# Two-layer modulated backbone with state-space and pooling mixing and feed-forward blocks

A Trainium2 kernel in Tile, and a series of changes to it. Each change is traced through the code, then its result is given.

The kernel runs two layers, each with a modulated norm, a mixing stage (state-space scan, pooling and gated branches) and a feed-forward stage, over six row tiles of 128 tokens. Large products use `mm3`, which takes each operand as two `float32r` parts and accumulates three matmuls in PSUM. Weights and parameters arrive through `wp`, `q4p` and `big` tiles, whose tags share a fixed number of slots, while tables prepared for later use go through DRAM tiles such as `Kd` and `Ed`. Data dependencies and slot releases are tracked per tile, and `issue_after` adds further order on one engine. Background generators (`bg`, `mods`, `mq`) interleave modulation and state-space preparation with the main work.

## The inputs

The reference program's inputs, by name, type and shape:

~~~text
x: float32 [1, 512, 1024]
c: float32 [1, 1024]
ctx: float32 [1, 256, 1024]
c_ctx: float32 [1024]
w_mod: float32 [2, 1024, 6144]
b_mod: float32 [2, 6144]
norm_mix_pre: float32 [2, 1024]
norm_mix_post: float32 [2, 1024]
norm_ffn_pre: float32 [2, 1024]
norm_ffn_post: float32 [2, 1024]
w_in: float32 [2, 1024, 1280]
w_out: float32 [2, 1024, 1024]
sgu_w: float32 [2, 4, 128, 128]
sgu_b: float32 [2, 4, 128]
ssm_lam_re: float32 [2, 2, 32, 64]
ssm_lam_im: float32 [2, 2, 32, 64]
ssm_log_dt: float32 [2, 2, 32]
ssm_b_re: float32 [2, 2, 32, 64, 16]
ssm_b_im: float32 [2, 2, 32, 64, 16]
ssm_c_re: float32 [2, 2, 32, 16, 64]
ssm_c_im: float32 [2, 2, 32, 16, 64]
ssm_d: float32 [2, 32, 16]
glu_w: float32 [2, 512, 512]
glu_b: float32 [2, 512]
pool_w: float32 [2, 4, 64, 64]
pool_scale: float32 [2, 256]
ffn_w_gate: float32 [2, 1024, 2816]
ffn_w_up: float32 [2, 1024, 2816]
ffn_w_down: float32 [2, 2816, 1024]
~~~

## The kernel

This version passes the check below. Parts that the changes do not touch are left out, as marked.

~~~python
import math
from contextlib import ExitStack
from itertools import chain
import numpy as np
import concourse.bass as bass
import concourse.tile as tile
from concourse import mybir
from concourse._compat import with_exitstack
F32 = mybir.dt.float32
I32 = mybir.dt.int32
F32R = mybir.dt.float32r
AF = mybir.ActivationFunctionType
ALU = mybir.AluOpType
D = 1024
SEQ = 512
CTX = 256
DEPTH = 2
D_IN = 1280
D_FF = 2816
NF = D_FF // 128
G = 32
EPS = 1e-6
POOL_WINDOWS = (2, 4, 8, 16)
NCH = 96
NQ4 = 9
PRE_A = 3
FPB = 3
PI_DN = float(np.nextafter(np.float32(math.pi), np.float32(0)))
# ... lines 29 to 31 left out
SIN_SCALE = float(np.nextafter(np.float32(2 * math.pi), np.float32(0)))
MAGIC = float(1.5 * 2 ** 23)
MAGIC_EXP = MAGIC + 127.0
# ... lines 35 to 47 left out
    def win(n, w):
        t = np.arange(n)
        lo = np.clip(t - w // 2, 0, n)
        hi = np.clip(t - w // 2 + w, 0, n)
        m = np.zeros((n, n), np.float64)
        for i in range(n):
            m[i, lo[i]:hi[i]] = 1.0 / (hi[i] - lo[i])
        return m - np.eye(n)
# ... lines 56 to 75 left out
def tile_backbone(ctx, tc, A, out):
    nc = tc.nc
    V, S, GP, PE = nc.vector, nc.scalar, nc.gpsimd, nc.tensor
    dma = nc.sync.dma_start
    dmap = nc.gpsimd.dma_start
    PS = bass.MemoryType.PSUM
    cst = ctx.enter_context(tc.tile_pool(name="cst", bufs=1))
    big = ctx.enter_context(tc.tile_pool(name="big", bufs=5))
    wp = ctx.enter_context(tc.tile_pool(name="wp", bufs=2))
    q4p = ctx.enter_context(tc.tile_pool(name="q4p", bufs=NQ4))
    sp = ctx.enter_context(tc.tile_pool(name="sp", bufs=1))
    pp = ctx.enter_context(tc.tile_pool(name="pp", bufs=4, space=PS))
    dr = ctx.enter_context(tc.tile_pool(name="dr", bufs=1, space=bass.MemoryType.DRAM))
    cnt = [0]
    def nm(s):
        cnt[0] += 1
        return f"{s}_{cnt[0]}"
    def q4(shape, dt=F32, s="q4"):
        return q4p.tile(shape, dt, tag="q4", name=nm(s))
    def f4(shape, s):
        return q4p.tile(shape, F32, tag="f4", name=nm(s), bufs=2)
    def bigt(shape, dt, s="big"):
        return big.tile(shape, dt, tag="big", name=nm(s))
    def acc():
        return pp.tile([128, 512], F32, tag="acc", bufs=3, name=nm("acc"))
    def aux():
        return pp.tile([128, 512], F32, tag="aux", bufs=3, name=nm("aux"))
    def prt():
        return pp.tile([128, 512], F32, tag="pr", bufs=1, name=nm("pr"))
    def mdt():
        return pp.tile([128, 512], F32, tag="md", bufs=1, name=nm("md"))
    last_v = [None]
    last_s = [None]
    last_pe = [None]
    def split(raw, hi, lo):
        S.copy(hi, raw)
        last_v[0] = V.tensor_sub(lo, raw, hi)
    def wblock(src, shape, tags=("whi", "wlo")):
        raw = wp.tile(shape, F32, tag="raw", name=nm("raw"), bufs=2)
        dma(raw, src)
        hi, lo = [wp.tile(shape, F32R, tag=t, name=nm("w"), bufs=2) for t in tags]
        split(raw, hi, lo)
        return hi, lo
    def mm3(ps, lhi, llo, rhi, rlo, start, stop):
        PE.matmul(ps, lhi, rhi, start=start, stop=False, skip_group_check=True)
        PE.matmul(ps, lhi, rlo, start=False, stop=False, skip_group_check=True)
        return PE.matmul(ps, llo, rhi, start=False, stop=stop, skip_group_check=True)
    def mm(ps, lhsT, rhs, start=True, stop=True, **k):
        return PE.matmul(ps, lhsT, rhs, start=start, stop=stop, skip_group_check=True, **k)
    def bc(ap, shape):
        return ap.to_broadcast(shape)
    ident = cst.tile([128, 128], F32, name="ident")
    dma(ident, A["k_id"])
    cr = f4([128, 1024], "cr")
    rows, vrow = cr[0:16, 128:256], cr[0:60, 0:128]
    dma(rows[0:8], A["c"].rearrange("b (k p) -> (b k) p", p=128))
    dma(rows[8:16], A["c_ctx"].rearrange("(k p) -> k p", p=128))
    dmask = cst.tile([128, 16], F32, name="dmask")
    par01 = cst.tile([128, 2], F32, name="par01")
    mask01 = cst.tile([128, 1, NCH], F32, name="mask01")
    mhalf = cst.tile([128, 1], F32, name="mhalf")
    V.memset(mhalf, -0.5)
    hpi = cst.tile([128, 1], F32, name="hpi")
    V.memset(hpi, 0.5 * math.pi)
    jrow = cst.tile([128, 1, NCH], F32, name="jrow")
    csil = cst.tile([128, 46], F32, name="csil")
    V.memset(csil, 0.0)
    ps = aux()
    PE.transpose(ps[:, :16], rows, ident[:16, :16])
    S.activation(csil[:, 0:16:2], ps[:, 0:8], AF.Silu)
    S.activation(csil[:, 1:16:2], ps[:, 8:16], AF.Silu)
    warm = cst.tile([128, 1], F32, name="warm")
    GP.tensor_scalar(warm, mhalf, -1.0, EPS, op0=ALU.mult, op1=ALU.add)
    GP.tensor_tensor(warm, warm, mhalf, op=ALU.pow)
    vecT = cst.tile([128, 60], F32, name="vecT")
    vecD = cst.tile([64, 4], F32, name="vecD")
    cols = [cst.tile([128, 4, 2, 8], F32, name=f"cols{l}") for l in range(DEPTH)]
    def rsq(ss, n, scale, more=None):
        t = sp.tile([128, 4], F32, tag="rs1", name=nm("rs1"), bufs=4)
        r = sp.tile([128, 4], F32, tag="rs2", name=nm("rs2"), bufs=8)
        if more is not None:
            GP.tensor_tensor(t[:, :n], ss, more, op=ALU.add)
            ss = t[:, :n]
        GP.tensor_scalar(t[:, :n], ss, scale, EPS, op0=ALU.mult, op1=ALU.add)
        GP.tensor_tensor(r[:, :n], t[:, :n], bc(mhalf, [128, n]), op=ALU.pow)
        return r
    def first_mod_loads(res):
        big_ = bigt([128, 3, 8, 256], F32, "wmod")
        where = {(0, 0): "rawm", (0, 1): "raw", (1, 0): "whi", (1, 1): "wlo", (2, 0): 0, (2, 1): 1, (3, 0): 2,
                 (3, 1): "rawm"}
        for (j, m), w in where.items():
            c_ = slice(1024 * m + 256 * j, 1024 * m + 256 * j + 256)
            if isinstance(w, int):
                t = big_[:, w]
                dma(t, A["w_mod"][0, :, c_].rearrange("(t p) c -> p t c", p=128))
                res[j, m] = [t[:, k] for k in range(8)]
            else:
                res[j, m] = []
                for h in range(2):
                    t = wp.tile([128, 4, 256], F32, tag=w, name=nm("wm"), bufs=2)
                    dma(t, A["w_mod"][0, 512 * h:512 * h + 512, c_].rearrange("(t p) c -> p t c", p=128))
                    res[j, m] += [t[:, k] for k in range(4)]
            if (j, m) == (0, 1):
                yield
    def first_mod_sums(j, w, ps):
        for k in range(8):
            for m in range(2):
                for hf in range(2):
                    c0 = 64 * m + 32 * hf
                    mm(ps[c0:c0 + 32, 128 * j:128 * j + 128], csil[:, 2 * k:2 * k + 32],
                       w[j, m][k][:, 128 * hf:128 * hf + 128], start=k == 0, stop=k == 7, tile_position=(0, c0))
    def first_mod(j, ps):
        M = sp.tile([128, 256], F32, tag="M", name=nm("M"), bufs=1)[:, 0:128]
        V.tensor_add(M, ps[:, 128 * j:128 * j + 128], fbias[:, j])
        ps = acc()
        mm(ps[:, :8], M, ident.rearrange("p (q z) -> p q z", z=32)[:, :, 0:2])
        pv = ps[:, :8].rearrange("p (m h r) -> p m r h", h=2, m=2)
        ks = slice(2 * j, 2 * j + 2)
        V.tensor_copy(cols[0][:, 1, :, ks], pv[:, 0])
        V.scalar_tensor_tensor(cols[0][:, 0, :, ks], pv[:, 1], 1.0,
                               bc(vecT[:, ks][:, None, :], [128, 2, 2]), op0=ALU.add, op1=ALU.mult)
    def bias_rows(l, m, lanes):
        M = sp.tile([128, 256], F32, tag="M", name=nm("M"), bufs=1)
        GP.memset(M, 0.0)
        for r in range(lanes):
            dmap(M[r:128:32, :], A["b_mod"][l, m * 1024:(m + 1) * 1024].rearrange("(j c) -> j c", j=4))
        return M
    def mod_rows(l, m, res):
        ps = mdt()
        for k in range(0, 8, 2):
            raw = [wp.tile([128, 1024], F32, name=nm("wm"), tag="rawm", bufs=2) for _ in range(2)]
            for kk in range(2):
                dmap(raw[kk], A["w_mod"][l, (k + kk) * 128:(k + kk + 1) * 128, m * 1024:(m + 1) * 1024])
            if k == 2:
                M = bias_rows(l, m, 2)
            for kk in (1, 0):
                for j in range(4):
                    mm(ps[32 * j:32 * j + 32, :256], csil[:, 2 * (k + kk):2 * (k + kk) + 32],
                       raw[kk][:, 256 * j:256 * j + 256], start=k == 0 and kk == 1, stop=k == 6 and kk == 0,
                       tile_position=(0, 32 * j))
            yield
        V.tensor_add(M, ps[:, :256], M)
        res.append(M)
    osel = cst.tile([128, 64], F32, name="osel")
    V.memset(osel, 0.0)
    V.memset(osel[:, 31:32], 1.0)
    def mod_rows_v(l, m, res, lanes):
        accs = [q4([128, 1024], s="macc") for _ in range(lanes)]
        for k in range(8):
            raw = wp.tile([128, 1024], F32, name=nm("wm"), tag="rawm", bufs=2)
            dmap(raw, A["w_mod"][l, k * 128:(k + 1) * 128, m * 1024:(m + 1) * 1024])
            for r in range(lanes):
                c_ = csil[:, 2 * k + r:2 * k + r + 1]
                if k == 0:
                    V.tensor_scalar(accs[r], raw, c_, None, op0=ALU.mult)
                else:
                    V.scalar_tensor_tensor(accs[r], raw, c_, accs[r], op0=ALU.mult, op1=ALU.add)
            yield
        M = bias_rows(l, m, lanes)
# ... lines 235 to 239 left out
        V.tensor_add(M, ps[:, :256], M)
        res.append(M)
    def mod_cols(l, m, q, npcol, lanes=None):
        res = []
        yield from mod_rows(l, m, res) if lanes is None else mod_rows_v(l, m, res, lanes)
        M = res[0]
        ps = mdt()
        for h in range(2):
            PE.transpose(ps[:, 128 * h:128 * h + 128], M[:, 128 * h:128 * h + 128], ident)
        pv = ps[:, :256].rearrange("p (h j r) -> p h j r", h=2, j=4)
        for r in range(2):
            o = cols[l][:, q, r, :].rearrange("p (j h) -> p h j", h=2)
# ... lines 252 to 259 left out
    def mod_G(l, m, lanes=None):
        res = []
        yield from mod_rows(l, m, res) if lanes is None else mod_rows_v(l, m, res, lanes)
        g_ = dr.tile([2, 4, 256], F32, name=nm("gd"))
        for r in range(2):
            dmap(g_[r], res[0][r:128:32, :])
        gd[l, m] = g_
        yield
    def load_G(l, m, lanes):
        nb = q4([128, 1024], s="nb")
        w = A["norm_mix_post" if m == 2 else "norm_ffn_post"]
        dma(nb, w[l:l + 1, :].to_broadcast([128, 1024]))
        Gs = {}
        for r in lanes:
            Gs[r] = q4([128, 1024], s="G")
            dma(Gs[r], gd[l, m][r:r + 1].rearrange("r j c -> r (j c)").to_broadcast([128, 1024]))
            V.tensor_mul(Gs[r], Gs[r], nb)
        return Gs
    def drain(g):
        for _ in g:
            pass
    def sumsq(x, junk):
        ss = sp.tile([128, 4], F32, tag="ss", name=nm("ss"), bufs=8)
        S.activation(junk, x, AF.Square, accum_out=ss[:, 0:1])
        return ss[:, 0:1]
    def norm_tile(x, dg, junk):
        ss = sumsq(x, junk)
        r = rsq(ss, 1, 1.0 / D)
        S.activation(dg, ident, AF.Copy, scale=r[:, 0:1])
    def to_hT(l, sub, pr, xs, dg, hhi, hlo, k2s=range(4), pair=None):
        lane = 1 if pr == 0 else 0
        for k2 in k2s:
            ps = (mdt if k2 % 2 else prt)() if pair is None else acc()
            for kk in range(2):
                for i in range(2):
                    k = 2 * k2 + kk
                    mm(ps[:, 256 * kk + 128 * i:256 * kk + 128 * i + 128],
                       xs[i][:, 128 * k:128 * k + 128], dg[i])
            if pair is not None:
                h32 = pair[(3 * k2 + pr) % 2]
                for kk in range(2):
                    k = 2 * k2 + kk
                    last_s[0] = S.activation(h32[:, kk], ps[:, 256 * kk:256 * kk + 256], AF.Identity,
                                             scale=cols[l][:, 2 * sub, lane, k:k + 1],
                                             bias=cols[l][:, 2 * sub + 1, lane, k:k + 1])
                o = (slice(None), slice(2 * k2, 2 * k2 + 2), slice(256 * pr, 256 * pr + 256))
                V.tensor_copy(hhi[o], h32)
                last_v[0] = V.tensor_sub(hlo[o], h32, hhi[o])
                continue
            for kk in range(2):
                k = 2 * k2 + kk
                h32 = sp.tile([128, 384], F32, tag="h32", name=nm("h32"), bufs=2)[:, 0:256]
                S.activation(h32, ps[:, 256 * kk:256 * kk + 256], AF.Identity,
                             scale=cols[l][:, 2 * sub, lane, k:k + 1],
                             bias=cols[l][:, 2 * sub + 1, lane, k:k + 1])
                o = (slice(None), k, slice(256 * pr, 256 * pr + 256))
                V.tensor_copy(hhi[o], h32)
                V.tensor_sub(hlo[o], h32, hhi[o])
    xd = {}
    ssm = {}
    def ssm_params():
        ldt = sp.tile([128, 5], F32, tag="ldt", name="ldt")
# ... lines 322 to 327 left out
        W = q4([128, 14, 64], s="pwork")
        R = q4([128, 6, 64], s="pres")
        def expo(x, t, h, sc):
            V.tensor_scalar(t, x, 1.0 / math.log(2.0), MAGIC_EXP, op0=ALU.mult, op1=ALU.add)
            V.tensor_scalar(sc.bitcast(I32), t.bitcast(I32), 23, None, op0=ALU.logical_shift_left)
            V.tensor_scalar(t, t, MAGIC_EXP, None, op0=ALU.subtract)
            V.scalar_tensor_tensor(x, t, -LN2_HI, x, op0=ALU.mult, op1=ALU.add)
            V.scalar_tensor_tensor(x, t, -LN2_LO, x, op0=ALU.mult, op1=ALU.add)
            V.tensor_scalar(h, x, 1.0 / 5040, None, op0=ALU.mult)
            for m in (720, 120, 24, 6, 2, 1):
                V.scalar_tensor_tensor(h, h, 1.0 / m, x, op0=ALU.add, op1=ALU.mult)
            V.tensor_mul(h, h, sc)
# ... lines 340 to 366 left out
        V.tensor_mul(sh, sh, sh)
        ssm["mark"] = V.tensor_scalar(cr, sh, -2.0, 1.0, op0=ALU.mult, op1=ALU.add)
        l1r, qr, l1i, qi = R[:, 0], R[:, 1], R[:, 2], R[:, 3]
        V.tensor_mul(l1r, ea, cr)
        V.tensor_mul(l1i, ea, sr)
        m1r = W[:, 10]
        V.tensor_mul(m1r, E1, cr)
        V.scalar_tensor_tensor(m1r, sh, -2.0, m1r, op0=ALU.mult, op1=ALU.add)
        inv, t2 = W[:, 11], W[:, 3]
        V.tensor_mul(inv, lre, lre)
# ... lines 377 to 387 left out
        PT = cst.tile([128, 8, 2, G], F32, name="PT")
        for b0, b1, dst in ((0, 4, slice(0, 8, 2)), (4, 6, slice(1, 8, 6))):
            ps = aux()
            for i in range(b0, b1):
                dup = q4([128, 2, 64], s="dup")
                V.tensor_copy(dup, R[:, i:i + 1, :].to_broadcast([128, 2, 64]))
                PE.transpose(ps[:, 128 * (i - b0):128 * (i - b0) + 128],
                             dup.rearrange("p a b -> p (a b)"), ident)
            pv = ps[:, :128 * (b1 - b0)].rearrange("p (i l k g) -> p i l k g", l=2, k=2, g=G)
            for kd in range(2):
                for l in range(2):
                    V.tensor_copy(PT[64 * kd:64 * kd + 64, dst, l, :],
                                  pv[64 * kd:64 * kd + 64, :, l, kd, :])
        V.tensor_scalar(PT[:, 3:6:2], PT[:, 4:7:2], -1.0, None, op0=ALU.mult)
        PW = cst.tile([128, 6, 2, G], F32, name="PW")
        tt = W[:, 0:4].rearrange("p (a l) (g) -> p a l g", a=2)[:, :, :, 0:G]
        def csq(o, a_):
            V.tensor_mul(tt[:, 0], a_[0], a_[0])
            V.tensor_mul(tt[:, 1], a_[1], a_[1])
            V.tensor_mul(o[1], a_[0], a_[1])
            V.tensor_sub(o[0], tt[:, 0], tt[:, 1])
            V.tensor_add(o[1], o[1], o[1])
# ... lines 410 to 412 left out
        lam = {1: (PT[:, 0], PT[:, 3:5]), 2: (PW[:, 0], PW[:, 2:4]), 4: (PW[:, 1], PW[:, 4:6])}
        ssm["lamc"] = {m: (p[0], p[1][:, ::-1]) for m, p in lam.items()}
        r8 = PT[:, 7]
        for _ in range(3):
            V.tensor_mul(r8, r8, r8)
        ssm["lam"], ssm["q"], ssm["turn"], ssm["r8"] = lam, (PT[:, 2], PT[:, 5:7]), PT[:, 1], r8
        yield
    def cmul(o, a_, b_, t):
        shape = list(o.shape)
        V.tensor_tensor(t, a_, b_[0].unsqueeze(1).unsqueeze(3).broadcast_to(shape), op=ALU.mult)
        V.tensor_tensor(o, a_[:, ::-1], b_[1].unsqueeze(3).broadcast_to(shape), op=ALU.mult)
        V.tensor_add(o, o, t)
    Ed, Fd, Kd, Td = {}, {}, {}, {}
    def dvec(l, blk, r0, nr):
        if r0 == 0:
            return vecT[:nr, 52 + 4 * l + blk:53 + 4 * l + blk]
        return vecD[:nr, blk:blk + 1]
    def prep_load(l):
        Br, Cr = q4([128, 2, 512], s="Br"), q4([128, 2, 4, 2, 64], s="Cr")
        for i, s_ in enumerate(("re", "im")):
            for k in range(2):
                dma(Br[64 * k:64 * k + 64, i].rearrange("p (g h) -> p g h", h=16),
                    A[f"ssm_b_{s_}"][l, k].rearrange("g p h -> p g h"))
                dma(Cr[:, i, :, k, :], A[f"ssm_c_{s_}"][l, k].rearrange("(b g) h p -> (g h) b p", b=4))
        return Br, Cr
    def prep_load_C(l):
        Cr = q4([128, 2, 4, 2, 64], s="Cr")
        for i, s_ in enumerate(("re", "im")):
            for k in range(2):
                dma(Cr[:, i, :, k, :], A[f"ssm_c_{s_}"][l, k].rearrange("(b g) h p -> (g h) b p", b=4))
        return Cr
    def prep_load_rows(l, raw):
        for i, s_ in enumerate(("re", "im")):
            dma(raw[32 * i:32 * i + 32], A[f"ssm_b_{s_}"][l].rearrange("k g a b -> g k (a b)"))
        return raw
    def rows_turned(raw, dst):
        v = raw.rearrange("q k (p h) -> q h k p", h=16)
        for hb in range(2):
            ps = aux()
            for h in range(8):
                PE.transpose(ps[:, 64 * h:64 * h + 64], v[:, 8 * hb + h], ident[0:64, 0:64])
            pv = ps.rearrange("p (h i g) -> p i g h", h=8, i=2)
            S.copy(dst[:, :, :, 8 * hb:8 * hb + 8], pv)
    def ssm_prep(l, Br, Cr, bufs=None):
# ... lines 457 to 461 left out
        def par(pair, gs):
            return pair[0][:, l, gs], pair[1][:, :, l, gs]
# ... lines 464 to 475 left out
        def tmps(n):
            return tmp[:, :, :ng, :n]
        def last_step(T, p):
            for g in range(ng):
                src, dst = T[:, :, g, 0:4, :], T[:, :, g, 4:8, :]
                pr_, ni_, pi_ = [q[:, l, g0 + g:g0 + g + 1] for q in (p[0], p[1][:, 0], p[1][:, 1])]
                t_ = tmp[:, :, g, :]
                S.activation(t_.rearrange("p i (m h) -> p i m h", h=16), src, AF.Copy, scale=pr_)
                for i, c_ in ((0, ni_), (1, pi_)):
                    V.scalar_tensor_tensor(dst[:, i].rearrange("p m h -> p (m h)"),
                                           src[:, 1 - i].rearrange("p m h -> p (m h)"), c_, t_[:, i],
                                           op0=ALU.mult, op1=ALU.add)
        def sl(T, a_, b_):
            return T[:, :, :, a_:b_, :].rearrange("p i g m h -> p i g (m h)")
        def buf(n, s_):
            t = q4([128, 2, 4, 8, 16], s=s_) if bufs is None else bufs[:, 2 * n:2 * n + 2]
            if bufs is None:
                return t
            return t.rearrange("p i (g m h) -> p i g m h", g=8, m=8)
        for g0 in range(0, G, ng):
# ... lines 496 to 499 left out
            for b4 in range(ng // 4):
# ... lines 501 to 510 left out
                T_ = dr.tile([128, 2 * 4 * NCH], F32, name=nm("Td"))
# ... lines 512 to 514 left out
            X = buf(0, "X")
# ... lines 516 to 525 left out
            XF = buf(1, "XF")
            for i in range(2):
                S.copy(XF[0:64, i], X[0:64, i, :, ::-1, :])
            for b4 in range(ng // 4):
                Et = q4([128, 8, 2, 64], s="Et")
                for k, T in ((0, XF), (1, X)):
                    rows = slice(64 * k, 64 * k + 64)
                    ps = prt() if l else aux()
                    for i in range(2):
                        for gg in range(4):
                            o = 64 * (2 * gg + i)
                            PE.transpose(ps[:, o:o + 64],
                                         T[rows, i, 4 * b4 + gg].rearrange("p m h -> p (m h)"),
                                         ident[rows, rows])
                    S.copy(Et[:, :, k], ps.rearrange("p (a q) -> p a q", q=64))
                E_ = dr.tile([128, 1024], F32, name=nm("Ed"))
                Ed[l, g0 // 4 + b4] = E_
                inst = dmap(E_, Et.rearrange("p a k q -> p (a k q)"))
                ssm.setdefault("late", inst)
            yield
            Y = buf(2, "Y")
# ... lines 547 to 554 left out
            if g0 % 8 == 0:
                Fd[l, blk] = dr.tile([128, 2, 8, 128], F32, name=nm("Fd"))
                Kd[l, blk] = dr.tile([8, 16, 240], F32, name=nm("Kd"))
            gl = slice(g0 % 8, g0 % 8 + ng)
            for i in range(2):
                S.copy(XF[64:128, i], Y[64:128, i, :, ::-1, :])
            for rows, T in ((slice(0, 64), Y), (slice(64, 128), XF)):
                dmap(Fd[l, blk][rows, :, gl], T[rows].rearrange("p i g m h -> p i g (m h)"))
            yield
            kl = q4([128, 2, 240], s="klag")
            nr = 16 * ng
            for half in range(2):
                ps = prt()
                n = (128, 112)[half]
                pv = ps[:, :2 * n].rearrange("p (g c) -> p g c", g=2)
                jobs = []
                for i in range(2):
                    for j in range(ng // 2):
                        c0 = 16 * g0 + 32 * j
                        lh, jr, g2 = bb[:, i, c0:c0 + 32], slice(32 * j, 32 * j + 32), slice(2 * j, 2 * j + 2)
                        if half == 0:
                            jobs.append((2 * i, pv[jr, :, 0:16], lh, Cb[:, i, g2, :], i == 0, False, (0, 32 * j)))
                            jobs.append((2 * i + 1, pv[jr, :, 16:128], lh[0:64],
                                         Y[0:64, i, g2, 0:7, :].rearrange("p g m h -> p g (m h)"),
                                         False, i == 1, (0, 32 * j)))
                        else:
                            jobs.append((i, pv[jr], lh[64:128],
                                         XF[64:128, i, g2, 1:8, :].rearrange("p g m h -> p g (m h)"),
                                         i == 0, i == 1, (64, 32 * j)))
                jobs.sort(key=lambda job: job[0])
                for _, o_, l_, r_, st, en, tp in jobs:
                    mm(o_, l_, r_, start=st, stop=en, tile_position=tp)
                o = slice(112, 240) if half == 0 else slice(0, 112)
                S.activation(kl[:nr, 0, o], pv[:nr, 0], AF.Copy, scale=par01[:nr, 0:1])
                V.scalar_tensor_tensor(kl[:nr, 1, o], pv[:nr, 1], par01[:nr, 1:2], kl[:nr, 0, o],
                                       op0=ALU.mult, op1=ALU.add)
            r0 = 16 * (g0 % 8)
            V.scalar_tensor_tensor(kl[:nr, 1, 112:128], dmask[:nr], dvec(l, blk, r0, nr), kl[:nr, 1, 112:128],
                                   op0=ALU.mult, op1=ALU.add)
            dmap(Kd[l, blk][gl].rearrange("g h x -> (g h) x"), kl[:nr, 1])
            yield
    def load_small(l):
        sm = q4([128, 6, 128], s="sm")
        wsT, pbd = sm[:, 0:4], sm[:, 4:6]
        raw = q4([128, 4, 128], s="sgu")
        dma(raw, A["sgu_w"][l].rearrange("h p q -> p h q"))
        ps = aux()
        for h in range(4):
            PE.transpose(ps[:, 128 * h:128 * h + 128], raw[:, h], ident)
        S.copy(wsT.rearrange("p h q -> p (h q)"), ps)
        V.memset(pbd, 0.0)
        for w in range(4):
            o = 64 * (w % 2)
            dma(pbd[o:o + 64, w // 2, o:o + 64], A["pool_w"][l, w])
        return wsT, pbd
    def mix_A(l, ps, i, wsT, mac, uv):
        vn, a_ = uv[:, 256:512], uv[:, 0:256]
        S.activation(uv, ps, AF.Gelu_apprx_tanh)
        bst = sp.tile([128, 4, 6], F32, tag="bst", name=nm("bst"), bufs=2)
        bag = sp.tile([128, 4, 2], F32, tag="bag", name=nm("bag"), bufs=2)
# ... lines 615 to 636 left out
    def pool_tail(l, m, n, o, pbd, mac):
        ps = prt()
        for pr in range(2):
            mm(ps[:, n * pr:n * pr + n], pbd[:, pr], m[:, n * pr:n * pr + n])
        for pr in range(2):
            sc = vecT[:, 40 + 2 * l + pr:41 + 2 * l + pr]
            p_ = ps[:, n * pr:n * pr + n]
            S.activation(mac[:, 0, 2 + pr, o], p_, AF.Identity, scale=sc)
            V.scalar_tensor_tensor(mac[:, 1, 2 + pr, o], p_, sc, mac[:, 0, 2 + pr, o],
                                   op0=ALU.mult, op1=ALU.subtract)
# ... lines 647 to 657 left out
    def mix_C_ctx(l, pzs, pbd, mac):
        q = f4([128, 1024], "cmixc")
        ps = prt()
        for kb in range(2):
# ... lines 662 to 664 left out
            for w in range(4):
                mm(ps[64 * (w % 2):64 * (w % 2) + 64, 256 * (w // 2):256 * (w // 2) + 256],
                   q[:, 256 * kb + 64 * w:256 * kb + 64 * w + 64], pc[:, w],
                   start=kb == 0 and w < 2, stop=kb == 1, tile_position=(0, 64 * (w % 2)))
        S.copy(q[:, 512:1024], ps)
        pool_tail(l, q[:, 512:1024], 256, slice(0, 256), pbd, mac)
    def load_ET(l, bt, Et, tab):
        dma(Et, Ed[l, bt])
        dma(tab, Td[l, bt])
        return Et.rearrange("p (g i q) -> p g i q", g=4, i=2), tab.rearrange("p (i g c) -> p i g c", i=2, g=4)
    def ssm_UV(l, bt, U, vt, ET=None):
        Et, tab = ET or load_ET(l, bt, q4([128, 1024], s="E"), q4([128, 768], s="tab"))
        for i in range(2):
            ps = aux()
            vv = ps[:, :4 * NCH].rearrange("p (g c) -> p g c", g=4)
            for g in range(4):
                last_pe[0] = mm(vv[:, g], Et[:, g, i], U[:, g])
            S.copy(vt[0:64, i], vv[0:64])
            S.copy(vt[64:128, i, :, 0:32], vv[64:128, :, 31::-1])
            S.copy(vt[64:128, i, :, 32:96], vv[64:128, :, 95:31:-1])
        return tab
    def ssm_FT(l, bt, Tw):
        blk, hb = bt // 2, bt % 2
        Ft = q4([128, 2, 4, 128], s="F")
        dma(Ft.rearrange("p i g c -> p i (g c)"), Fd[l, blk][:, :, 4 * hb:4 * hb + 4].rearrange("p i g c -> p i (g c)"))
        if hb == 0:
            T_ = q4([128, 8, 128], s="T")
            for s in range(8):
                dma(T_[16 * s:16 * s + 16], Kd[l, blk][:, :, 16 * (7 - s):16 * (7 - s) + 128]
                    .rearrange("g h c -> h g c"))
            Tw[0] = T_
        return Ft, Tw[0]
    def ssm_rot(l, bt, vt, tab, wk):
        T1, T2, T3, S_, dec = wk
        r8 = ssm["r8"][:, l, 4 * bt:4 * bt + 4]
        GP.tensor_tensor(dec, bc(mask01, [128, 4, NCH]), bc(r8[:, :, None], [128, 4, NCH]), op=ALU.mult)
        co, si = [tab[:, i:i + 1].to_broadcast([128, 2, 4, NCH]) for i in range(2)]
        V.tensor_mul(T1, vt, co)
        V.tensor_mul(T2, vt[:, ::-1], si)
# ... lines 704 to 706 left out
        for i in range(2):
            V.tensor_tensor_scan(fl(T1[:, i]), fl(dec), fl(T1[:, i]), 0.0, op0=ALU.mult, op1=ALU.add)
        c0 = 31 if l else 0
        if l == 0 and bt < 2:
            GP.memset(S_[0:64, :, :, 0:1], 0.0)
            GP.memset(S_[64:128, :, :, 31:32], 0.0)
        w = 95 - c0
        co, si = [tab[:, i:i + 1, :, c0:95].to_broadcast([128, 2, 4, w]) for i in range(2)]
        T1, T3, X = [t_[:, :, :, c0:95] for t_ in (T1, T3, vt)]
        V.tensor_mul(T3, T1, co)
        V.tensor_mul(X, T1[:, ::-1], si)
        V.tensor_sub(T3[:, 0], T3[:, 0], X[:, 0])
        V.tensor_add(T3[:, 1], T3[:, 1], X[:, 1])
        S.copy(S_[0:64, :, :, c0 + 1:96], T3[0:64])
        S.copy(S_[64:128, :, :, 95:31:-1], T3[64:128, :, :, 31 - c0:95 - c0])
        if c0 == 0:
            S.copy(S_[64:128, :, :, 30::-1], T3[64:128, :, :, 0:31])
    def ssm_y(l, bt, U, FT, S_, yst, g_):
        Ft, T_ = FT
        ps = aux()
        c0 = 32 if l else 0
        nc_ = 96 - c0
        pv = ps[:, :4 * nc_].rearrange("p (g c) -> p g c", g=4)
        for g in range(4):
            mm(pv[:, g], T_[:, 4 * (bt % 2) + g], U[:, g, c0:], start=True, stop=False)
            mm(pv[:, g], Ft[:, 0, g], S_[:, 0, g, c0:], start=False, stop=False)
            last_pe[0] = mm(pv[:, g], Ft[:, 1, g], S_[:, 1, g, c0:], start=False, stop=True)
        yt = yst[:, 0:4 * nc_]
        S.activation(yt, ps[:, :4 * nc_], AF.Gelu_apprx_tanh)
        yd = dr.tile([8, 16, 4, nc_], F32, name=nm("yd"))
        dma(yd.rearrange("t h g c -> (t h) (g c)"), yt)
        for g in range(4):
            p0 = 64 * (bt % 2) + 16 * g
            dma(g_[p0:p0 + 16, :, c0:], yd[:, :, g, :].rearrange("t h c -> h t c"))
    bg = []
    def bgstep(n):
        while bg and n > 0:
            try:
                next(bg[0])
                n -= 1
            except StopIteration:
                bg.pop(0)
    def mixing(l, hhi, hlo, small, filler):
# ... lines 750 to 760 left out
        def z_B(m):
# ... lines 762 to 768 left out
            zd = dr.tile([8, 16, 8, NCH], F32, name=nm("zd"))
# ... lines 770 to 774 left out
        for m in range(1 if lat_only else 4):
            z_B(m)
            if m == 0:
                ET = load_ET(l, 0, zslot[:, 3840:4864], zslot[:, 4864:5632])
# ... lines 779 to 821 left out
        def fills():
            if lat_only:
                yield from fill_A((2, 3))
                yield from fill_A((4, 5))
            else:
                yield from fill_A(range(3))
                yield from fill_A(range(3, 6))
            yield from fill_C()
# ... lines 830 to 838 left out
        def Ub(bt):
            return zU[:, bt // 2, 4 * (bt % 2):4 * (bt % 2) + 4]
        Tw = [None]
        tab = ssm_UV(l, 0, Ub(0), vts[0], ET)
        FT = ssm_FT(l, 0, Tw)
        def y_of(bt):
            ssm_y(l, bt, Ub(bt), FT, t768[3 + bt % 2], ysts[bt % 4], gr[bt // 2])
        for bt in range(8):
# ... lines 847 to 853 left out
            if bt >= 1:
                y_of(bt - 1)
                FT = ssm_FT(l, bt, Tw)
# ... lines 857 to 862 left out
        with tc.high_priority(offset=0):
            y_of(7)
            filler(100)
            gT = bigt([128, 2, 4, 768], F32R, "gT")
            c0 = 32 if lat_only else 0
            graw = [t_[:, :, c0:].rearrange("p t c -> p c t") for t_ in gr]
            for q in range(4):
                oh, ol = [gT[:, i, q, 8 * c0:].rearrange("p (c t) -> p c t", t=8) for i in range(2)]
                S.copy(oh, graw[q])
                V.tensor_sub(ol, graw[q], oh)
        next(op)
        mb = bigt([128, 2, 4, 768], F32R, "mb")
        tok0 = 256 if lat_only else 0
        nh = (768 - tok0) // 2
        glu = A["glu_w"][l].rearrange("(k p) c -> p k c", p=128)
        with tc.high_priority(offset=0):
            gw = [wblock(glu[:, :, 256 * mh:256 * mh + 256], [128, 4, 256]) for mh in range(2)]
            jobs = [(m, h) for m in range(4) for h in range(2)]
            for j0 in range(0, 8, 3):
                pss = {}
                for ks in (range(3), (3,)):
                    for m, h in jobs[j0:j0 + 3]:
                        if (m, h) not in pss:
                            pss[m, h] = aux()
                        hi, lo = gw[m // 2]
                        c_ = slice(128 * (m % 2), 128 * (m % 2) + 128)
                        o = slice(tok0 + nh * h, tok0 + nh * h + nh)
                        for k in ks:
                            mm3(pss[m, h][:, :nh], hi[:, k, c_], lo[:, k, c_], gT[:, 0, k, o], gT[:, 1, k, o],
                                k == 0, k == 3)
                for m, h in jobs[j0:j0 + 3]:
                    o = slice(tok0 + nh * h, tok0 + nh * h + nh)
                    cs = slice(nh // 8 * h, nh // 8 * h + nh // 8)
                    sg = q4([128, 512], s="sg")[:, :nh]
                    S.activation(sg, pss[m, h][:, :nh], AF.Sigmoid,
# ... lines 898 to 902 left out
        return op.send(mb)
    def square(src, ss, h):
        jk = f4([128, 512], "jk")
        S.activation(jk, src, AF.Square, accum_out=ss[:, h:h + 1])
    def residual(xt, u, ss):
        r = rsq(ss[:, 0:1], 1, 1.0 / D, more=ss[:, 1:2])
        V.scalar_tensor_tensor(xt, u, r[:, 0:1], xt, op0=ALU.mult, op1=ALU.add)
    def sums():
        t = sp.tile([128, 6, 2], F32, tag="sss", name=nm("ss"), bufs=2)
        return [t[:, i] for i in range(6)]
    def out_proj(l, mac, Gs):
# ... lines 914 to 919 left out
            def one(i, k, w):
                o = slice(128 * i, 128 * i + 128)
                t_, c_ = src[k]
                mm3(pss[i], t_[:, 0, c_, o], t_[:, 1, c_, o], w[0][:, k % 2], w[1][:, k % 2],
                    k == order[0], k == order[-1] + 1)
# ... lines 925 to 954 left out
        for rnd, h in ((tiles, 0), (tiles[:half], 1), (tiles[half:], 1)):
# ... lines 956 to 961 left out
            for i in rnd:
# ... lines 963 to 969 left out
                xo = dr.tile([128, 1024], F32, name=nm("xd"))
# ... lines 971 to 977 left out
    def ffn(l, h2, filler):
# ... lines 979 to 989 left out
        for pi, (f0, nf) in enumerate(parts):
# ... lines 991 to 1020 left out
            def block(f, h, tags=("whi", "wlo")):
                return wblock(wd[:, f0 + f:f0 + f + 2, 512 * h:512 * h + 512], [128, 2, 512], tags)
            def product(i, f, w, ps):
                o = slice(128 * i, 128 * i + 128)
                mm3(ps, act[0][:, f, o], act[1][:, f, o], w[0][:, f % 2], w[1][:, f % 2], f == 0, f == nf - 1)
            def run(rnd, h, pss):
                for f in range(0, nf, 2):
                    if not last:
                        filler("down")
                    w = block(f, h)
                    for ff in range(2):
                        for i in rnd:
                            product(i, f + ff, w, pss[i])
            def add(i, h, ps):
                d = mt[:, i, 512 * h:512 * h + 512]
                if pi == 0:
                    S.copy(d, ps)
                else:
                    V.tensor_add(d, d, ps)
# ... lines 1040 to 1046 left out
            for rnd, h in rounds:
# ... lines 1048 to 1058 left out
                for i in rnd:
# ... lines 1060 to 1064 left out
                    if last and h == 1:
                        xt = xts[i]
                        if lat_only:
                            r = rsq(sq[i][:, 0:1], 1, 1.0 / D, more=sq[i][:, 1:2])
                            for hf in range(2):
                                c_ = slice(512 * hf, 512 * hf + 512)
                                V.scalar_tensor_tensor(xt[:, c_], mt[:, i, c_], r[:, 0:1], xt[:, c_],
                                                       op0=ALU.mult, op1=ALU.add)
                                dma(out[0, 128 * (i - 2):128 * (i - 2) + 128, c_], xt[:, c_])
                            continue
                        residual(xt, mt[:, i], sq[i])
                        xo = dr.tile([128, 1024], F32, name=nm("xd"))
                        dmap(xo, xt)
                        xd[i] = xo
                        dg[i] = mt[:, i, 0:128]
# ... lines 1080 to 1088 left out
    er, ecb = q4([16, 1024], F32R, "er"), q4([128, 1024], s="ec")
    ect, fbias = ecb[:, 0:512], ecb[:, 512:1024].rearrange("p (j c) -> p j c", j=4)
    dmas = nc.scalar.dma_start
    dmas(cr[0:16, 256:776], A["k_er"])
    dmas(ect, A["k_ec"])
    dmas(jrow, A["k_j"][:, None, :])
    for n_, r0, w in (("norm_mix_pre", 0, 16), ("norm_ffn_pre", 16, 16), ("glu_b", 32, 8),
                      ("pool_scale", 40, 4), ("sgu_b", 44, 8), ("ssm_d", 52, 8)):
        a_ = A[n_]
        if n_ == "sgu_b":
            s_ = a_.rearrange("l h q -> (l h) q")
        elif n_ == "ssm_d":
            s_ = a_.rearrange("l (b g) h -> (l b) (g h)", b=4)
        else:
            s_ = a_.rearrange("l (k p) -> (l k) p", p=128)
        dmap(vrow[r0:r0 + w], s_)
    GP.memset(fbias, 0.0)
    for m in range(2):
        for hf in range(2):
            c0 = 64 * m + 32 * hf
            src = A["b_mod"][0:1, 1024 * m:1024 * m + 1024].rearrange("o (j h c) -> o h j c", j=4, h=2)[:, hf]
            dmap(fbias[c0:c0 + 2], src.to_broadcast([2, 4, 128]))
    for h in range(2):
        dma(xall[:, 2 + 2 * h:4 + 2 * h], A["x"][0, 256 * h:256 * h + 256].rearrange("(t p) c -> p t c", p=128))
    dma(xall[:, 0:2], A["ctx"][0].rearrange("(t p) c -> p t c", p=128))
    wm0 = {}
    loads = first_mod_loads(wm0)
    next(loads)
    pzb = bigt([128, 6, 1024], F32, "pz")
    brows = prep_load_rows(0, pzb[0:64, 4:6])
    drain(loads)
    BC0 = brows, prep_load_C(0)
    dma(dmask, A["k_dm"])
    dma(par01, A["k_par"])
    dma(mask01, A["k_m01"][:, None, :])
    next(params)
    ps = aux()
    V.tensor_copy(er[:, 0:512], cr[0:16, 256:768])
    V.tensor_copy(er[:, 512:1024].rearrange("p (r q) -> p r q", q=64),
                  cr[0:16, 768:776].unsqueeze(2).broadcast_to([16, 8, 64]))
    PE.transpose(ps[:, :60], vrow, ident[:60, :60])
    V.tensor_copy(vecT, ps[:, :60])
    PE.transpose(ps[0:64, 64:124], vrow[:, 64:128], ident[:60, :60])
    V.tensor_copy(vecD, ps[0:64, 120:124])
    dg = q4([128, 6, 128], s="dg")
    with tc.issue_after(ssm["mark"].ins):
        for i in range(6):
            if i >= 2:
# ... lines 1137 to 1141 left out
            norm_tile(xall[:, i], dg[:, i], f4([128, 1024], "jk"))
    bg.append(ssm_prep(0, *BC0, bufs=pzb))
    bgstep(6)
    hh = [bigt([128, 8, 768], F32R, "h") for _ in range(2)]
    with tc.high_priority(offset=600):
        fps = mdt()
        h32s = f4([128, 2, 2, 256], "h32s")
        for j in range(4):
            first_mod_sums(j, wm0, fps)
            first_mod(j, fps)
            for pr in range(3):
                to_hT(0, 0, pr, (xall[:, 2 * pr], xall[:, 2 * pr + 1]), (dg[:, 2 * pr], dg[:, 2 * pr + 1]), *hh, k2s=(j,),
                      pair=[h32s[:, 0], h32s[:, 1]])
    with tc.issue_after(last_v[0].ins), tc.issue_after(last_s[0].ins):
        bgstep(2)
    small = load_small(0)
    for i in range(6):
        if i < 2:
            xd[i] = A["ctx"][0, 128 * i:128 * i + 128, :]
            continue
        xd[i] = dr.tile([128, 1024], F32, name=nm("xd"))
        with tc.issue_after(ssm["late"].ins):
            dmap(xd[i], xall[:, i])
    bgstep(6)
    for l in range(DEPTH):
# ... lines 1167 to 1173 left out
        def mfill(n):
            if l == 0:
                for _ in range(n):
                    with tc.issue_after(last_pe[0].ins):
                        next(mods, None)
# ... lines 1179 to 1184 left out
        def filler(where):
            if l == 0:
                if where == "end":
                    bgstep(1000)
                    drain(mq)
                    return
                with tc.issue_after(last_v[0].ins):
                    bgstep(2)
                    for _ in range(2 if where == "down" else 1):
                        next(mq, None)
# ... lines 1195 to 1197 left out
_INS = ["x", "c", "ctx", "c_ctx", "w_mod", "b_mod", "norm_mix_pre", "norm_mix_post", "norm_ffn_pre",
# ... lines 1199 to 1201 left out
_OUTS = [((1, 512, 1024), "float32")]
def kernel(**inputs):
# ... lines 1204 to 1209 left out
    for name, a in named.items():
        arrays[f"in_{name}_dram"] = a
        args[name] = nc.dram_tensor(f"in_{name}_dram", a.shape, mybir.dt.from_np(a.dtype),
                                    kind="ExternalInput").ap()
    outs = []
    for i, (shape, dtype) in enumerate(_OUTS):
        dt = mybir.dt.from_np(np.dtype(dtype))
        outs.append(nc.dram_tensor(f"out_{i}_dram", shape, dt, kind="ExternalOutput").ap())
# ... lines 1218 to 1222 left out
~~~

## The check

Each version is built for the chip and then run in the instruction-level simulator with its race detector on. The run must end, and the outputs must be finite and agree with the reference within bounds. A version can fail by a data race (a PSUM bank conflict among them), a semaphore race, a deadlock, NaN or inf, wrong values, a read of memory that it has not written, or a refusal by the build. The simulator fills memory that was never written with NaN and refuses most reads of bytes that still belong to an earlier tile. Tile gives a tile its slot at its first write; tiles of one tag take their slots in the order in which the code first writes them, while other ready work may be reordered; a deadlock over slots is found when the kernel is built.

## Change 1, to the kernel above

~~~diff
--- before.py
+++ after.py
@@ -1092,6 +1092,8 @@
     dmas(cr[0:16, 256:776], A["k_er"])
     dmas(ect, A["k_ec"])
     dmas(jrow, A["k_j"][:, None, :])
+    for m in range(2):
+        dmas(cr[64 + 32 * m:65 + 32 * m, :], A["b_mod"][0:1, 1024 * m:1024 * m + 1024])
     for n_, r0, w in (("norm_mix_pre", 0, 16), ("norm_ffn_pre", 16, 16), ("glu_b", 32, 8),
                       ("pool_scale", 40, 4), ("sgu_b", 44, 8), ("ssm_d", 52, 8)):
         a_ = A[n_]
@@ -1101,13 +1103,11 @@
             s_ = a_.rearrange("l (b g) h -> (l b) (g h)", b=4)
         else:
             s_ = a_.rearrange("l (k p) -> (l k) p", p=128)
-        dmap(vrow[r0:r0 + w], s_)
-    GP.memset(fbias, 0.0)
-    for m in range(2):
-        for hf in range(2):
-            c0 = 64 * m + 32 * hf
-            src = A["b_mod"][0:1, 1024 * m:1024 * m + 1024].rearrange("o (j h c) -> o h j c", j=4, h=2)[:, hf]
-            dmap(fbias[c0:c0 + 2], src.to_broadcast([2, 4, 128]))
+        dmas(vrow[r0:r0 + w], s_)
+    dmas(dmask, A["k_dm"])
+    dmas(par01, A["k_par"])
+    dmas(mask01, A["k_m01"][:, None, :])
+    BC0 = prep_load(0)
     for h in range(2):
         dma(xall[:, 2 + 2 * h:4 + 2 * h], A["x"][0, 256 * h:256 * h + 256].rearrange("(t p) c -> p t c", p=128))
     dma(xall[:, 0:2], A["ctx"][0].rearrange("(t p) c -> p t c", p=128))
~~~

The change moves the small parameter loads to the scalar queue, loads two `b_mod` rows into `cr`, drops the memset and loads of `fbias`, and calls `prep_load(0)` ahead of the existing `BC0` assignment. Two things are to be checked: whether every `q4` tile written after the added `Br` and `Cr` can still get a slot, and whether `fbias` is written before `first_mod` reads it.

`prep_load` makes two tiles of tag `"q4"`, `Br` and `Cr`, from a pool of `NQ4 = 9` slots. In this call they are only loaded: `BC0 = brows, prep_load_C(0)` rebinds the name before the pair is handed on. A tile is released when its accessors are done, so both slots return once the loads land, and later `q4` tiles can take them.

`fbias` is a view of `ecb[:, 512:1024]`. `ecb` takes its slot through `dmas(ect, A["k_ec"])`, and `ect` is `ecb[:, 0:512]`, the other half. The upper half was written by `GP.memset(fbias, 0.0)` and `dmap(fbias[c0:c0 + 2], ...)`, and the diff deletes both. The added `b_mod` loads go to rows 64 and 96 of `cr`, a tile of tag `"f4"`.

`first_mod(0, fps)` then executes `V.tensor_add(M, ps[:, 128 * j:128 * j + 128], fbias[:, j])`, which reads columns 512 to 639 of `ecb` on 128 partitions. These bytes were not written in this tile. On a chip the add would take stale bytes as the bias.

Verdict: it reads memory that it has not written, or goes out of bounds.

Result: the version read memory that it had not written, or went out of bounds.

~~~text
RuntimeError: Attempt to read data for sbuf tensor ec_6_111 (id: 25) accessed memory that's uninitialized
~~~

## Change 2, to the kernel above

~~~diff
--- before.py
+++ after.py
@@ -173,7 +173,7 @@
                 res[j, m] = []
                 for h in range(2):
                     t = wp.tile([128, 4, 256], F32, tag=w, name=nm("wm"), bufs=2)
-                    dma(t, A["w_mod"][0, 512 * h:512 * h + 512, c_].rearrange("(t p) c -> p t c", p=128))
+                    ssm["wmod"] = dma(t, A["w_mod"][0, 512 * h:512 * h + 512, c_].rearrange("(t p) c -> p t c", p=128))
                     res[j, m] += [t[:, k] for k in range(4)]
             if (j, m) == (0, 1):
                 yield
@@ -391,8 +391,8 @@
             for i in range(b0, b1):
                 dup = q4([128, 2, 64], s="dup")
                 V.tensor_copy(dup, R[:, i:i + 1, :].to_broadcast([128, 2, 64]))
-                PE.transpose(ps[:, 128 * (i - b0):128 * (i - b0) + 128],
-                             dup.rearrange("p a b -> p (a b)"), ident)
+                ssm["turned"] = PE.transpose(ps[:, 128 * (i - b0):128 * (i - b0) + 128],
+                                             dup.rearrange("p a b -> p (a b)"), ident)
             pv = ps[:, :128 * (b1 - b0)].rearrange("p (i l k g) -> p i l k g", l=2, k=2, g=G)
             for kd in range(2):
                 for l in range(2):
@@ -563,35 +563,51 @@
             yield
             kl = q4([128, 2, 240], s="klag")
             nr = 16 * ng
+            both = ng == 4
+            if both:
+                ps = prt()
+            jobs = []
             for half in range(2):
-                ps = prt()
+                if not both:
+                    ps, jobs = prt(), []
                 n = (128, 112)[half]
+                q0 = 64 if both and half else 0
                 pv = ps[:, :2 * n].rearrange("p (g c) -> p g c", g=2)
-                jobs = []
                 for i in range(2):
                     for j in range(ng // 2):
                         c0 = 16 * g0 + 32 * j
-                        lh, jr, g2 = bb[:, i, c0:c0 + 32], slice(32 * j, 32 * j + 32), slice(2 * j, 2 * j + 2)
+                        lh, jr, g2 = bb[:, i, c0:c0 + 32], slice(q0 + 32 * j, q0 + 32 * j + 32), slice(2 * j, 2 * j + 2)
                         if half == 0:
                             jobs.append((2 * i, pv[jr, :, 0:16], lh, Cb[:, i, g2, :], i == 0, False, (0, 32 * j)))
                             jobs.append((2 * i + 1, pv[jr, :, 16:128], lh[0:64],
                                          Y[0:64, i, g2, 0:7, :].rearrange("p g m h -> p g (m h)"),
                                          False, i == 1, (0, 32 * j)))
                         else:
-                            jobs.append((i, pv[jr], lh[64:128],
+                            jobs.append((2 * i + 1, pv[jr], lh[64:128],
                                          XF[64:128, i, g2, 1:8, :].rearrange("p g m h -> p g (m h)"),
-                                         i == 0, i == 1, (64, 32 * j)))
+                                         i == 0, i == 1, (64, q0 + 32 * j)))
+                if both and not half:
+                    continue
                 jobs.sort(key=lambda job: job[0])
                 for _, o_, l_, r_, st, en, tp in jobs:
                     mm(o_, l_, r_, start=st, stop=en, tile_position=tp)
-                o = slice(112, 240) if half == 0 else slice(0, 112)
-                S.activation(kl[:nr, 0, o], pv[:nr, 0], AF.Copy, scale=par01[:nr, 0:1])
-                V.scalar_tensor_tensor(kl[:nr, 1, o], pv[:nr, 1], par01[:nr, 1:2], kl[:nr, 0, o],
-                                       op0=ALU.mult, op1=ALU.add)
+                for hf in range(2) if both else (half,):
+                    o = slice(112, 240) if hf == 0 else slice(0, 112)
+                    pr_ = slice(64 * hf, 64 * hf + 64) if both else slice(0, nr)
+                    w = (128, 112)[hf]
+                    pv = ps[:, :2 * w].rearrange("p (g c) -> p g c", g=2)
+                    S.activation(kl[pr_, 0, o], pv[pr_, 0], AF.Copy, scale=par01[pr_, 0:1])
+                    V.scalar_tensor_tensor(kl[pr_, 1, o], pv[pr_, 1], par01[pr_, 1:2], kl[pr_, 0, o],
+                                           op0=ALU.mult, op1=ALU.add)
             r0 = 16 * (g0 % 8)
             V.scalar_tensor_tensor(kl[:nr, 1, 112:128], dmask[:nr], dvec(l, blk, r0, nr), kl[:nr, 1, 112:128],
                                    op0=ALU.mult, op1=ALU.add)
-            dmap(Kd[l, blk][gl].rearrange("g h x -> (g h) x"), kl[:nr, 1])
+            Ko = Kd[l, blk][gl].rearrange("g h x -> (g h) x")
+            if both:
+                dmap(Ko[:, 112:240], kl[0:64, 1, 112:240])
+                dmap(Ko[:, 0:112], kl[64:128, 1, 0:112])
+            else:
+                dmap(Ko, kl[:nr, 1])
             yield
     def load_small(l):
         sm = q4([128, 6, 128], s="sm")
@@ -690,7 +706,7 @@
         if hb == 0:
             T_ = q4([128, 8, 128], s="T")
             for s in range(8):
-                dma(T_[16 * s:16 * s + 16], Kd[l, blk][:, :, 16 * (7 - s):16 * (7 - s) + 128]
+                dmap(T_[16 * s:16 * s + 16], Kd[l, blk][:, :, 16 * (7 - s):16 * (7 - s) + 128]
                     .rearrange("g h c -> h g c"))
             Tw[0] = T_
         return Ft, Tw[0]
@@ -1117,11 +1133,12 @@
     pzb = bigt([128, 6, 1024], F32, "pz")
     brows = prep_load_rows(0, pzb[0:64, 4:6])
     drain(loads)
-    BC0 = brows, prep_load_C(0)
-    dma(dmask, A["k_dm"])
-    dma(par01, A["k_par"])
-    dma(mask01, A["k_m01"][:, None, :])
     next(params)
+    with tc.issue_after(ssm["wmod"].ins):
+        BC0 = brows, prep_load_C(0)
+        dma(dmask, A["k_dm"])
+        dma(par01, A["k_par"])
+        dma(mask01, A["k_m01"][:, None, :])
     ps = aux()
     V.tensor_copy(er[:, 0:512], cr[0:16, 256:768])
     V.tensor_copy(er[:, 512:1024].rearrange("p (r q) -> p r q", q=64),
@@ -1147,7 +1164,10 @@
         fps = mdt()
         h32s = f4([128, 2, 2, 256], "h32s")
         for j in range(4):
-            first_mod_sums(j, wm0, fps)
+            with ExitStack() as st:
+                if j == 0:
+                    st.enter_context(tc.issue_after(ssm["turned"].ins))
+                first_mod_sums(j, wm0, fps)
             first_mod(j, fps)
             for pr in range(3):
                 to_hT(0, 0, pr, (xall[:, 2 * pr], xall[:, 2 * pr + 1]), (dg[:, 2 * pr], dg[:, 2 * pr + 1]), *hh, k2s=(j,),
~~~

The change puts both `klag` halves in one `prt()` tile when `ng == 4`, moves the `T_` loads to the gpsimd queue, and reorders the start-up loads with `issue_after`. Two things are to be checked: whether both halves' matmuls accumulate on their own partitions of `ps` and reach their own columns of `Kd`, and whether the edges on `ssm["wmod"]` and `ssm["turned"]` leave `q4` and `rawm` free of a cycle.

With `ng == 4`, half 0 writes partitions 0–63 (`q0 = 0`) and half 1 partitions 64–127 (`q0 = 64`) of one bank. In quadrants 0 and 1 the key-0 job starts and keys 1 to 3 do not; in quadrants 2 and 3 key 1 starts and key 3 adds. The Trainium skill (PSUM — Partial Sum Buffer) confines a starting matmul's clearing to the quadrants it writes, so neither half clears the other's bits. `(64, q0 + 32 * j)` matches operand rows 64–127 and the output's first partition. The stores fill `Ko[:, 112:240]` and `Ko[:, 0:112]`: 128 + 112 = 240 columns of 64 rows.

`ssm["wmod"]` ends as the second `(3, 1)` load. Its tag `rawm` has two slots, held by `(0, 0)` until `first_mod_sums(0, ...)` has read them. Those matmuls follow `ssm["turned"]`, the transpose of the sixth `dup`. `next(params)` precedes `prep_load_C(0)`, so each `dup` is first written before `Cr`. The order is `dup`, transpose, `first_mod_sums`, `rawm`, `ssm["wmod"]`, `Cr`, and no link points back.

Verdict: it passes the check.

Result: the version passed the check.

## Change 3, on top of change 2

~~~diff
--- before.py
+++ after.py
@@ -205,7 +205,7 @@
         for k in range(0, 8, 2):
             raw = [wp.tile([128, 1024], F32, name=nm("wm"), tag="rawm", bufs=2) for _ in range(2)]
             for kk in range(2):
-                dmap(raw[kk], A["w_mod"][l, (k + kk) * 128:(k + kk + 1) * 128, m * 1024:(m + 1) * 1024])
+                dma(raw[kk], A["w_mod"][l, (k + kk) * 128:(k + kk + 1) * 128, m * 1024:(m + 1) * 1024])
             if k == 2:
                 M = bias_rows(l, m, 2)
             for kk in (1, 0):
@@ -223,7 +223,7 @@
         accs = [q4([128, 1024], s="macc") for _ in range(lanes)]
         for k in range(8):
             raw = wp.tile([128, 1024], F32, name=nm("wm"), tag="rawm", bufs=2)
-            dmap(raw, A["w_mod"][l, k * 128:(k + 1) * 128, m * 1024:(m + 1) * 1024])
+            dma(raw, A["w_mod"][l, k * 128:(k + 1) * 128, m * 1024:(m + 1) * 1024])
             for r in range(lanes):
                 c_ = csil[:, 2 * k + r:2 * k + r + 1]
                 if k == 0:
@@ -706,7 +706,7 @@
         if hb == 0:
             T_ = q4([128, 8, 128], s="T")
             for s in range(8):
-                dmap(T_[16 * s:16 * s + 16], Kd[l, blk][:, :, 16 * (7 - s):16 * (7 - s) + 128]
+                dma(T_[16 * s:16 * s + 16], Kd[l, blk][:, :, 16 * (7 - s):16 * (7 - s) + 128]
                     .rearrange("g h c -> h g c"))
             Tw[0] = T_
         return Ft, Tw[0]
@@ -732,9 +732,9 @@
         V.tensor_mul(T3, T1, co)
         V.tensor_mul(X, T1[:, ::-1], si)
         V.tensor_sub(T3[:, 0], T3[:, 0], X[:, 0])
-        V.tensor_add(T3[:, 1], T3[:, 1], X[:, 1])
+        dv = V.tensor_add(T3[:, 1], T3[:, 1], X[:, 1])
         S.copy(S_[0:64, :, :, c0 + 1:96], T3[0:64])
-        S.copy(S_[64:128, :, :, 95:31:-1], T3[64:128, :, :, 31 - c0:95 - c0])
+        ssm["rot"] = [dv, S.copy(S_[64:128, :, :, 95:31:-1], T3[64:128, :, :, 31 - c0:95 - c0])]
         if c0 == 0:
             S.copy(S_[64:128, :, :, 30::-1], T3[64:128, :, :, 0:31])
     def ssm_y(l, bt, U, FT, S_, yst, g_):
@@ -884,8 +884,11 @@
             graw = [t_[:, :, c0:].rearrange("p t c -> p c t") for t_ in gr]
             for q in range(4):
                 oh, ol = [gT[:, i, q, 8 * c0:].rearrange("p (c t) -> p c t", t=8) for i in range(2)]
-                S.copy(oh, graw[q])
-                V.tensor_sub(ol, graw[q], oh)
+                with ExitStack() as st:
+                    for ins in ssm["rot"] if q == 2 else ():
+                        st.enter_context(tc.issue_after(ins.ins))
+                    S.copy(oh, graw[q])
+                    V.tensor_sub(ol, graw[q], oh)
         next(op)
         mb = bigt([128, 2, 4, 768], F32R, "mb")
         tok0 = 256 if lat_only else 0
@@ -1133,12 +1136,12 @@
     pzb = bigt([128, 6, 1024], F32, "pz")
     brows = prep_load_rows(0, pzb[0:64, 4:6])
     drain(loads)
-    next(params)
     with tc.issue_after(ssm["wmod"].ins):
         BC0 = brows, prep_load_C(0)
         dma(dmask, A["k_dm"])
         dma(par01, A["k_par"])
         dma(mask01, A["k_m01"][:, None, :])
+    next(params)
     ps = aux()
     V.tensor_copy(er[:, 0:512], cr[0:16, 256:768])
     V.tensor_copy(er[:, 512:1024].rearrange("p (r q) -> p r q", q=64),
@@ -1165,8 +1168,6 @@
         h32s = f4([128, 2, 2, 256], "h32s")
         for j in range(4):
             with ExitStack() as st:
-                if j == 0:
-                    st.enter_context(tc.issue_after(ssm["turned"].ins))
                 first_mod_sums(j, wm0, fps)
             first_mod(j, fps)
             for pr in range(3):
~~~

The change moves the `w_mod` and `T_` loads to the sync queue, queues part of the `gT` split behind `ssm["rot"]`, runs `next(params)` after the `BC0` loads, and drops the `ssm["turned"]` edge. Two things are to be checked: whether `first_mod_sums` can free the `rawm` slots without waiting for `Cr`, and whether `ssm["rot"]` names instructions that never wait on the `gT` split.

The two `rawm` slots go first to the two `(0, 0)` loads. `(3, 1)` needs both again, and its second load is `ssm["wmod"]`. The matmuls of `first_mod_sums(0, ...)` that return the slots read `csil` and the `w[0, m]` tiles, already loaded, and write `fps` of tag `"md"`. None of these operands is a `q4` tile. The matmuls therefore free `rawm`, `ssm["wmod"]` issues, `Cr` follows it, and `W`, `R` and `dup`, now after `Cr` in the order of first writes, come after it.

`ssm["rot"]` holds `dv`, the `V.tensor_add` into `T3`, and an `S.copy` from `T3` to `S_`. Their operands are `T3`, `X` and `S_`; the split reads `graw` and writes `gT`. When `q == 2` looks the list up, both instructions are already traced, so the edges run from later code to earlier: `V.tensor_sub` behind `dv`, `S.copy` behind `S.copy`. `gT` takes its slot at `q == 0`, which has no edge. The moved loads keep their tile dependencies, whichever queue issues them.

Verdict: it passes the check.

Result: the version passed the check.

## Change 4, on top of change 3

~~~diff
--- before.py
+++ after.py
@@ -205,7 +205,7 @@
         for k in range(0, 8, 2):
             raw = [wp.tile([128, 1024], F32, name=nm("wm"), tag="rawm", bufs=2) for _ in range(2)]
             for kk in range(2):
-                dma(raw[kk], A["w_mod"][l, (k + kk) * 128:(k + kk + 1) * 128, m * 1024:(m + 1) * 1024])
+                dmap(raw[kk], A["w_mod"][l, (k + kk) * 128:(k + kk + 1) * 128, m * 1024:(m + 1) * 1024])
             if k == 2:
                 M = bias_rows(l, m, 2)
             for kk in (1, 0):
@@ -223,7 +223,7 @@
         accs = [q4([128, 1024], s="macc") for _ in range(lanes)]
         for k in range(8):
             raw = wp.tile([128, 1024], F32, name=nm("wm"), tag="rawm", bufs=2)
-            dma(raw, A["w_mod"][l, k * 128:(k + 1) * 128, m * 1024:(m + 1) * 1024])
+            dmap(raw, A["w_mod"][l, k * 128:(k + 1) * 128, m * 1024:(m + 1) * 1024])
             for r in range(lanes):
                 c_ = csil[:, 2 * k + r:2 * k + r + 1]
                 if k == 0:
@@ -706,7 +706,7 @@
         if hb == 0:
             T_ = q4([128, 8, 128], s="T")
             for s in range(8):
-                dma(T_[16 * s:16 * s + 16], Kd[l, blk][:, :, 16 * (7 - s):16 * (7 - s) + 128]
+                dmap(T_[16 * s:16 * s + 16], Kd[l, blk][:, :, 16 * (7 - s):16 * (7 - s) + 128]
                     .rearrange("g h c -> h g c"))
             Tw[0] = T_
         return Ft, Tw[0]
@@ -1136,12 +1136,12 @@
     pzb = bigt([128, 6, 1024], F32, "pz")
     brows = prep_load_rows(0, pzb[0:64, 4:6])
     drain(loads)
+    next(params)
     with tc.issue_after(ssm["wmod"].ins):
         BC0 = brows, prep_load_C(0)
         dma(dmask, A["k_dm"])
         dma(par01, A["k_par"])
         dma(mask01, A["k_m01"][:, None, :])
-    next(params)
     ps = aux()
     V.tensor_copy(er[:, 0:512], cr[0:16, 256:768])
     V.tensor_copy(er[:, 512:1024].rearrange("p (r q) -> p r q", q=64),
@@ -1168,6 +1168,8 @@
         h32s = f4([128, 2, 2, 256], "h32s")
         for j in range(4):
             with ExitStack() as st:
+                if j == 0:
+                    st.enter_context(tc.issue_after(ssm["turned"].ins))
                 first_mod_sums(j, wm0, fps)
             first_mod(j, fps)
             for pr in range(3):
~~~

The change returns the `w_mod` and `T_` loads to the gpsimd queue, runs `next(params)` before the `BC0` loads, and restores the `ssm["turned"]` edge on the first `first_mod_sums`. Two things are to be checked: whether the transposes behind `ssm["turned"]` can run before `Cr` takes its `q4` slot, and whether each `T_` load waits until the `Kd` stores it reads have landed.

`next(params)` again stands above the `BC0` block, so the printed `q4` first writes run `ecb`, `W` and `R`, then six `dup`, then `Cr`. With nine slots, `ecb`, `W` and `R` leave six for the `dup` tiles, and each `dup` is released after its `PE.transpose`. `Cr` comes behind `ssm["wmod"]`, the second `(3, 1)` load, which waits for a `rawm` slot held by a `(0, 0)` tile. `first_mod_sums(0, ...)` frees that slot after `ssm["turned"]`, whose inputs are `dup` and `ident`. The transposes thus need nothing that follows `Cr`.

`Kd[l, blk]` is a DRAM tile, so its accesses are tracked like any other. Each `T_` load reads `Kd[l, blk][:, :, 16 * (7 - s):16 * (7 - s) + 128]`, which over `s` = 0 to 7 covers columns 0 to 239. The stores write columns 112–239 and 0–111 when `ng == 4`, or all 240 at once. The read-after-write edge makes the load wait for each overlapping store's completion semaphore. Sharing the gpsimd queue supplies no such order, and none is taken from it.

Verdict: it passes the check.

Result: the version passed the check.

## Change 5, on top of change 3

~~~diff
--- before.py
+++ after.py
@@ -205,7 +205,7 @@
         for k in range(0, 8, 2):
             raw = [wp.tile([128, 1024], F32, name=nm("wm"), tag="rawm", bufs=2) for _ in range(2)]
             for kk in range(2):
-                dma(raw[kk], A["w_mod"][l, (k + kk) * 128:(k + kk + 1) * 128, m * 1024:(m + 1) * 1024])
+                dmap(raw[kk], A["w_mod"][l, (k + kk) * 128:(k + kk + 1) * 128, m * 1024:(m + 1) * 1024])
             if k == 2:
                 M = bias_rows(l, m, 2)
             for kk in (1, 0):
@@ -223,7 +223,7 @@
         accs = [q4([128, 1024], s="macc") for _ in range(lanes)]
         for k in range(8):
             raw = wp.tile([128, 1024], F32, name=nm("wm"), tag="rawm", bufs=2)
-            dma(raw, A["w_mod"][l, k * 128:(k + 1) * 128, m * 1024:(m + 1) * 1024])
+            dmap(raw, A["w_mod"][l, k * 128:(k + 1) * 128, m * 1024:(m + 1) * 1024])
             for r in range(lanes):
                 c_ = csil[:, 2 * k + r:2 * k + r + 1]
                 if k == 0:
~~~

The change returns the `w_mod` loads in `mod_rows` and `mod_rows_v` to the gpsimd queue and leaves the rest as it was. Two things are to be checked: whether the readers of each `raw` can release its `rawm` slot without needing work queued behind the next load on gpsimd, and whether every reader of `raw` waits for its load to land.

`mod_rows` takes two `raw` tiles per step, both slots of `rawm`, and frees them with 2 × 4 = 8 matmuls. These read `csil` and `raw[kk]` and write `ps` from `mdt()`. At `k == 2`, `bias_rows` puts `GP.memset` and `dmap` on gpsimd, but its `M` is first read by `V.tensor_add(M, ps[:, :256], M)` after the last step, so none of these matmuls waits for it. In `mod_rows_v` the readers are `V.tensor_scalar` and `V.scalar_tensor_tensor` on `raw`, a `csil` column and `accs[r]`, which vector itself writes. While gpsimd holds the next load, tensor or vector can finish with the slots.

Each reader has a read-after-write edge to its load, so it waits for that load's completion. The Trainium skill (DMA: Bandwidth & Descriptors) states that a load from gpsimd gets +1 from all 16 engines, each after its own data, so the full 16 covers the `[128, 1024]` tile. The copy neither transposes nor accumulates, and gpsimd issues plain loads. The readers get complete rows, as they did from sync.

Verdict: it passes the check.

Result: the version passed the check.

## Change 6, on top of change 3

~~~diff
--- before.py
+++ after.py
@@ -205,7 +205,7 @@
         for k in range(0, 8, 2):
             raw = [wp.tile([128, 1024], F32, name=nm("wm"), tag="rawm", bufs=2) for _ in range(2)]
             for kk in range(2):
-                dma(raw[kk], A["w_mod"][l, (k + kk) * 128:(k + kk + 1) * 128, m * 1024:(m + 1) * 1024])
+                dmap(raw[kk], A["w_mod"][l, (k + kk) * 128:(k + kk + 1) * 128, m * 1024:(m + 1) * 1024])
             if k == 2:
                 M = bias_rows(l, m, 2)
             for kk in (1, 0):
@@ -223,7 +223,7 @@
         accs = [q4([128, 1024], s="macc") for _ in range(lanes)]
         for k in range(8):
             raw = wp.tile([128, 1024], F32, name=nm("wm"), tag="rawm", bufs=2)
-            dma(raw, A["w_mod"][l, k * 128:(k + 1) * 128, m * 1024:(m + 1) * 1024])
+            dmap(raw, A["w_mod"][l, k * 128:(k + 1) * 128, m * 1024:(m + 1) * 1024])
             for r in range(lanes):
                 c_ = csil[:, 2 * k + r:2 * k + r + 1]
                 if k == 0:
@@ -1168,6 +1168,8 @@
         h32s = f4([128, 2, 2, 256], "h32s")
         for j in range(4):
             with ExitStack() as st:
+                if j == 0:
+                    st.enter_context(tc.issue_after(ssm["turned"].ins))
                 first_mod_sums(j, wm0, fps)
             first_mod(j, fps)
             for pr in range(3):
~~~

The change returns the later `w_mod` loads to the gpsimd queue and orders the first `first_mod_sums` behind `ssm["turned"]`, with `next(params)` still after the `BC0` loads. Two things are to be checked: whether the transposes behind `ssm["turned"]` can run before `first_mod_sums` frees the `rawm` slots that `ssm["wmod"]` needs, and whether the gpsimd loads of `raw` land before their readers run.

`ssm["wmod"]` is overwritten on each split load and ends as the second load of `(3, 1)`, tag `rawm`, `bufs=2`. Both slots are held by the two `(0, 0)` tiles until the matmuls of `first_mod_sums(0, ...)` read `w[0, 0]`. Those matmuls now sit behind `ssm["turned"]`, the transpose of the sixth `dup`. Each `dup` is a `q4` tile written in `next(params)`, which stands below the `BC0` block. Tiles of one tag are first written in code order, so `Cr` must be written before any `dup`. `Cr` is loaded under `tc.issue_after(ssm["wmod"].ins)`.

The circle closes: `(3, 1)` waits for `rawm`, `rawm` for `first_mod_sums`, `first_mod_sums` for the transpose, the transpose for `dup`, `dup` for `Cr`, and `Cr` for `(3, 1)`. Two of two `rawm` slots stay taken. The `(0, 1)` tiles likewise keep both `raw` slots, which the first `wblock` needs.

At the second place, each reader of a gpsimd-loaded `raw` has a read-after-write edge to its load, which suffices, but the build stops on the circle.

Verdict: it deadlocks.

Result: the version deadlocked.

~~~text
DeadlockException: Deadlock detected!
Tile wm_17_152 (needed by I-153, InstDMACopy from kernel.py::176) is waiting for a slot of tag 'rawm' of pool 'wp' (bufs=2); all of that tag's slots are held by wm_8_130, wm_9_132.
Tile raw_131_981 (needed by I-982, InstDMACopy from kernel.py::115) is waiting for a slot of tag 'raw' of pool 'wp' (bufs=2); all of that tag's slots are held by wm_10_134, wm_11_136.
If the tiles on a line above must be live at the same time, raise bufs= for their tag or give some of them another tag.
  line 1241, in kernel: with tile.TileContext(nc, schedule_with_timeline_sim=True) as tc:
~~~
